# A change to a kernel

A Trainium2 kernel in raw Bass. Each change is traced through the code before it is run; then its result is given, and at the end why.

## The inputs

From the reference program:

~~~python
D_MODEL = 1024
BATCH = 1
SEQ = 256
DEPTH = 2
EPS = 1e-6
ROPE_THETA = 10000.0
D_FF = 2816
CONV_K = 4
BLOCK = 128
D_MIX = 2 * D_MODEL
SSD_WIDTH = D_MIX // 2
SSD_HEAD_DIM = 64
SSD_HEADS = SSD_WIDTH // SSD_HEAD_DIM
SSD_GROUPS = 2
SSD_STATE = 128
SSD_CONV_DIM = SSD_WIDTH + 2 * SSD_GROUPS * SSD_STATE
SSD_CHUNK = 128
ML_WIDTH = D_MIX - SSD_WIDTH
ML_HEADS = 4
ML_V_DIM = ML_WIDTH // ML_HEADS
ML_QK_DIM = ML_V_DIM // 2
ML_CHUNK = 128
HY_SPLITS = (SSD_WIDTH, SSD_CONV_DIM, SSD_HEADS, ML_HEADS * ML_QK_DIM, ML_HEADS * ML_QK_DIM,
             ML_WIDTH, ML_WIDTH, ML_HEADS, ML_HEADS)
HY_IN = sum(HY_SPLITS)
ATT_HEAD_DIM = 64
ATT_HEADS = D_MODEL // ATT_HEAD_DIM
IDX_HEADS = ATT_HEADS // 2
IDX_DIM = ATT_HEAD_DIM
TOPK_MAX = 256
SA_SPLITS = (ATT_HEADS * ATT_HEAD_DIM, ATT_HEAD_DIM, ATT_HEAD_DIM, IDX_HEADS * IDX_DIM, IDX_DIM, IDX_HEADS)
SA_IN = sum(SA_SPLITS)
N_EVEN = (DEPTH + 1) // 2
N_ODD = DEPTH // 2
GRID_W = 64
NA_HEADS = 8
NA_HEAD_DIM = 64
def setup_inputs(seed=0):
    out = dict(first_inputs(seed))
    for name, value in second_inputs(seed + 1).items():
        if name != "x":
            out[name + "_2"] = value
    return out
def setup_inputs(seed=0):
    import zlib
    import numpy as np
    out = dict(_drawn_inputs(seed))
    spreads = {}
    factors = {'hy_conv_b': 2.89,
     'hy_d_skip': 3.611,
     'hy_igate_bias': 64.0,
     'hy_mlstm_norm': 3.438,
     'sa_q_norm': 8.0,
     'sa_k_norm': 8.0,
     'na_q_norm_2': 8.0,
     'na_k_norm_2': 8.0,
     'na_rpb_2': 5.971,
     'gla_gf_up_2': 2.669,
     'gla_gf_bias_2': 22.546,
     'gla_gb_bias_2': 43.04,
     'gla_out_norm_2': 3.886,
     'mla_cq_norm_2': 8.0,
     'mla_ckv_norm_2': 8.0,
     'mla_q_norm_2': 8.0,
     'mla_k_norm_2': 8.0,
     'ffn2_norm_2': 2.696,
     'gla_gb_up_2': 8.0}
    for name, (base, spread) in spreads.items():
        noise = np.random.default_rng([zlib.crc32(name.encode()), seed]).standard_normal(out[name].shape)
        drawn = base * np.exp(spread * noise) if base else spread * noise
        out[name] = __import__('jax').numpy.asarray(drawn.astype(out[name].dtype))
    for name, factor in factors.items():
        out[name] = (out[name] * factor).astype(out[name].dtype)
    return out
~~~

## The kernel

This version passes the check below. Parts that the changes do not touch are left out, as marked.

~~~python
from contextlib import ExitStack
import concourse.bass as bass
import numpy as np
from concourse import mybir
F32 = mybir.dt.float32
F32R = mybir.dt.float32r
BF16 = mybir.dt.bfloat16
I32 = mybir.dt.int32
ALU = mybir.AluOpType
ACT = mybir.ActivationFunctionType
AX = mybir.AxisListType
P = 128
S = 256
TT = S // P
D = 1024
KD = D // P
FF = 2816
# ... lines 18 to 21 left out
SLOTS = 4
LEAD = 3
SLOT = 2048
COLS = 256
CHUNKS = FF // COLS
FF_K = FF // P
DOWN_KS = ((0, 8), (8, 16), (16, FF_K))
# ... lines 29 to 51 left out
SA_TILES = (4, 5, 6, 0, 1, 2, 3)
SA_W = [min(COLS, SA_IN - i * COLS) for i in SA_TILES]
# ... lines 54 to 77 left out
C_ID, C_CAUS_T, C_INV = 0, 128, 256
# ... lines 79 to 83 left out
FFN_PIECES = [SLOT] * FFN_UP + [COLS * (k1 - k0) for _ in range(4) for k0, k1 in DOWN_KS]
MIXER_PIECES = [[SLOT] * (6 + 4 + 12 + 8), [KD * w for w in SA_W] + [SLOT] * 4]
MIXER_PIECES += [[(k1 - k0) * 2 * Z_HALF for k0, k1 in Z_FIRST_KS] + [SLOT] * 2 + [2 * MLA_H * MLA_QK] + [SLOT] * 11
                 + [SLOT] * (3 * (4 + 2) + 4)] * 2
STAGES = 3 * len(MIXER_PIECES)
# ... lines 89 to 132 left out
        self.see, self.banks, self.piece = Tally(), Banks(), 0
# ... lines 134 to 139 left out
def two_blocks(nc, A, out):
    with ExitStack() as ctx:
# ... lines 142 to 145 left out
        xT = sb("xT", [P, KD, S])
        hT = sb("hT", [P, 2, KD, S], F32R)
        with ExitStack() as m:
            raw = sb("raw", [P, SLOTS, SLOT], where=m)
        part_lo = sb("part_lo", [P, SLOTS, SLOT], F32R)
        part_hi = sb("part_hi", [P, SLOTS, SLOT], F32R)
# ... lines 152 to 181 left out
        x_tok = squares[:, :].rearrange("p (a d) -> p a d", a=TT)
# ... lines 183 to 194 left out
        with ExitStack() as m:
            ff = sb("ff", [P, 2, FF_K, S], F32R, where=m)
# ... lines 197 to 288 left out
        raw_in = [sem(f"raw_in{i}") for i in range(SLOTS)]
# ... lines 290 to 293 left out
        piece_done = sem("piece_done")
# ... lines 295 to 318 left out
        out_done = sem("out_done")
# ... lines 320 to 322 left out
        down_low, down_added, first_full, first_ready = (
            sem("down_low_rows"), sem("down_added"), sem("last_pair_first_full"), sem("last_pair_first_ready"))
        out_full = sem("out_full")
        acc_full, acc_taken = sem("acc_full"), sem("acc_taken")
        x_ready, hT_hi, hT_ready = sem("x_ready"), sem("hT_hi"), sem("hT_ready")
# ... lines 328 to 339 left out
        x_token = sem("x_token")
# ... lines 341 to 346 left out
        steps = {n: sem(f"{n}_step") for n in ("pe", "act", "dve", "pool", "sp")}
        ident = const[:, C_ID:C_ID + P]
# ... lines 349 to 376 left out
        def load(t, src):
# ... lines 378 to 381 left out
            dst = raw[:, n % SLOTS, 0:k * src.shape[2]].rearrange("p (k c) -> p k c", k=k)
            t.e.dma_start(dst, src).then_inc(raw_in[n % SLOTS], 16)
# ... lines 384 to 391 left out
        def split_hi(t, n):
            if n < len(PIECES):
                size = PIECES[n]
                t.e.wait_ge(raw_in[n % SLOTS], 16 * (n // SLOTS + 1))
                t.e.activation(part_hi[:, n % SLOTS, 0:size], raw[:, n % SLOTS, 0:size], ACT.Copy).then_inc(hi_ready, 1)
        def split_lo(t, n):
            if n < len(PIECES):
                size = PIECES[n]
                t.e.wait_ge(hi_ready, n + 1)
                t.e.tensor_tensor(part_lo[:, n % SLOTS, 0:size], raw[:, n % SLOTS, 0:size],
                                  part_hi[:, n % SLOTS, 0:size].bitcast(F32), ALU.subtract).then_inc(lo_ready, 1)
# ... lines 403 to 408 left out
        def through(t):
            return SLOTS + t.piece
        def arrived(t):
# ... lines 412 to 414 left out
            return n % SLOTS
        def slot_cols(s, part, w=COLS):
            return parts[part][:, s, 0:KD * w].rearrange("p (k c) -> p k c", k=KD)
# ... lines 418 to 435 left out
        def ffn_sync(t, wg, wu, wd):
# ... lines 437 to 445 left out
                load_cols(t, wu, COLS * c)
            down = wd.rearrange("(k p) c -> p k c", p=P)
            for b in range(4):
                for k0, k1 in DOWN_KS:
                    load(t, down[:, k0:k1, b * COLS:(b + 1) * COLS])
        def up_banks(c, which):
            return (acc if c % 2 else bank)[:, 2 * which:2 * which + 2, :]
        def high_of(banks):
            return banks[:, :, 0:S]
        def low_of(banks):
            return banks[:, :, S:2 * S]
        def down_banks(b):
# ... lines 458 to 473 stand in the diff
            def narrow(f, ks):
                for k in ks:
                    if f == 0:
                        hi_k(k)
                    pe.matmul(up_banks(0, 0)[:, f, 0:S], slot_cols(s, 1)[:, k, f * P:(f + 1) * P], hT[:, 0, k, :],
                              start=(k == 0), stop=False, skip_group_check=True)
            def both(f, ks):
                for k in ks:
                    if f == 0:
                        both_k(k)
                    mm = pe.matmul(up_banks(0, 0)[:, f, :].rearrange("p (h s) -> p h s", h=2),
                                   slot_cols(s, 0)[:, k, f * P:(f + 1) * P], hT[:, :, k, :], start=False,
                                   stop=(k == KD - 1), skip_group_check=True)
                return mm
            for f in range(2):
                narrow(f, range(0, KD - 2))
                both(f, range(0, KD - 2))
            for k in (KD - 2, KD - 1):
                for f in range(2):
                    narrow(f, (k,))
# ... lines 494 to 496 left out
        def ffn_up_opening(t, hi_k, both_k):
            pe = t.e
            for g in range(2):
                ks = range(g * KD // 2, (g + 1) * KD // 2)
# ... lines 501 to 504 left out
                for f in range(2):
                    for k in ks:
                        if f == 0:
                            hi_k(k)
                        pe.matmul(up_banks(0, 0)[:, f, 0:S], slot_cols(0, 1)[:, k, f * P:(f + 1) * P], hT[:, 0, k, :],
                                  start=(k == 0), stop=False, skip_group_check=True)
                for k in ks:
                    both_k(k)
                    for f in range(2):
                        mm = pe.matmul(up_banks(0, 0)[:, f, :].rearrange("p (h s) -> p h s", h=2),
                                       slot_cols(0, 0)[:, k, f * P:(f + 1) * P], hT[:, :, k, :], start=False,
                                       stop=(k == KD - 1), skip_group_check=True)
            mm.then_inc(piece_done, 1)
        def down_tile(pe, rows_hl, moving, d, first, last, passes=PASSES):
            for g, w in passes:
                mm = pe.matmul(acc[:, d // 2, (d % 2) * S:(d % 2 + 1) * S], rows_hl(w)[:, d * P:(d + 1) * P], moving(g),
# ... lines 521 to 538 stand in the diff
            all_taken(t)
            if k == 0:
                ffn_up_opening(t, *hT_waits(t))
            else:
                ffn_up_first(t, arrived(t), *hT_waits(t))
            ffn_up(t, 0, arrived(t), 1, between=lambda: root_col_tensor(t, acc[:, 3, :]))
            done = CHUNKS * k
            for c in range(1, CHUNKS):
                for which in range(2):
                    s = arrived(t)
                    if c == 1 and which == 0:
                        pe.wait_ge(acc_taken, 4 * t.acc_uses)
                    if c == 1 and which == 1:
# ... lines 552 to 554 left out
                        root_row_tensor(t, bank[:, 3, :])
                    if c > 1:
                        pe.wait_ge(up_out if which else gate_out, done + c - 1)
                    if c == 2 and which == 1:
                        pe.wait_ge(root_row_ready, t.roots)
                    ffn_up(t, c, s, which)
            last_of_acc, last_of_bank = done + CHUNKS - 1, done + CHUNKS
            room = ((gate_out, last_of_acc), (gate_out, last_of_bank), (up_out, last_of_bank), (up_out, last_of_acc))
            for b in range(4):
                for j, (k0, k1) in enumerate(DOWN_KS):
                    s = arrived(t)
                    if j == 0:
                        pe.wait_ge(*room[b])
# ... lines 568 to 584 stand in the diff
            for c in range(CHUNKS):
                n = CHUNKS * k + c
                v = silu_gate[:, c % 2, :]
                act.wait_ge(piece_done, SLOTS + p + 2 * c + 1)
                if c:
                    act.wait_ge(gate_out, n)
                else:
                    act.wait_ge(sums_ready, 3 * (k // 2) + 2 * (k % 2) + 1)
                act.activation(low_rows[:, 0, :, :], low_of(up_banks(c, 0)), ACT.Copy).then_inc(gate_low, 1)
                next_hi(t)
                if c:
                    act.wait_ge(gate_scaled, n + 1)
                    act.activation(v, v, ACT.Silu).then_inc(silu_ready, 1)
                act.wait_ge(piece_done, SLOTS + p + 2 * c + 2)
                if c:
                    act.wait_ge(up_out, n)
                act.activation(low_rows[:, 1, :, :], low_of(up_banks(c, 1)), ACT.Copy).then_inc(up_low, 1)
# ... lines 602 to 612 left out
                act.activation(ff[:, 0, 2 * c:2 * c + 2, :], v.rearrange("p (f s) -> p f s", f=2), ACT.Copy)\
# ... lines 614 to 616 left out
        def ffn_down_scalar(t, at):
            act = t.e
            def high(k):
                act.activation(hT[:, 0, k, :], xT[:, k, :], ACT.Copy, scale=gain[:, at + k:at + k + 1]).then_inc(hT_hi, 1)
            def low_out(f0, f1):
                act.activation(down_rows[:, f0:f1, :], low_of(down_banks(b))[:, f0:f1, :], ACT.Copy).then_inc(down_low, 1)
            for b in range(4):
                next_hi(t)
                next_hi(t)
                if at is None and b:
                    x_out_scalar(t, b - 1)
                if b < 3:
                    act.wait_ge(piece_done, SLOTS + t.piece + 1)
                    low_out(0, 2)
                    next_hi(t)
                    act.wait_ge(x_ready, t.see(x_ready))
                    if at is not None:
# ... lines 634 to 646 stand in the diff
                if at is not None:
                    act.activation(square_rows[:, b, :, :], xT[:, 2 * b:2 * b + 2, :], ACT.Square).then_inc(x_squares, 1)
            next_hi(t)
# ... lines 650 to 658 stand in the diff
            for c in range(CHUNKS):
                n = CHUNKS * k + c
                v = silu_gate[:, c % 2, :].rearrange("p (f s) -> p f s", f=2)
                dve.wait_ge(piece_done, SLOTS + p + 2 * c + 1)
                dve.wait_ge(gate_low, n + 1)
                dve.tensor_tensor(v, high_of(up_banks(c, 0)), low_rows[:, 0, :, :], ALU.add).then_inc(gate_out, 1)
                if c == 0:
                    next_lo(t)
                    root_col_vector(t, acc[:, 3, :])
                else:
                    dve.wait_ge(gate_out, n + 1)
                    dve.tensor_tensor(v, v, root_rows(2), ALU.mult).then_inc(gate_scaled, 1)
                    next_lo(t)
                dve.wait_ge(piece_done, SLOTS + p + 2 * c + 2)
                dve.wait_ge(up_low, n + 1)
                dve.tensor_tensor(up_rows, high_of(up_banks(c, 1)), low_rows[:, 1, :, :], ALU.add).then_inc(up_out, 1)
# ... lines 675 to 686 left out
                dve.wait_ge(gated_hi, n + 1)
                dve.tensor_tensor(ff[:, 1, 2 * c:2 * c + 2, :], v, ff[:, 0, 2 * c:2 * c + 2, :].bitcast(F32), ALU.subtract)\
                    .then_inc(gated_ready, 1)
                if c == 1 and k == 0:
                    setup_vector(t)
        def ffn_down_vector(t, at):
            dve = t.e
            def added(k0, k1, sig):
                v, f0, f1 = xT[:, k0:k1, :], k0 % 2, k0 % 2 + k1 - k0
                dve.wait_ge(down_low, t.see(down_low))
                dve.scalar_tensor_tensor(v, high_of(down_banks(b))[:, f0:f1, :], 0.5, v, ALU.mult, ALU.add)\
                    .then_inc(down_added, 1)
# ... lines 699 to 704 stand in the diff
                                         hT[:, 0, k, :].bitcast(F32), ALU.mult, ALU.subtract).then_inc(hT_ready, 1)
            for b in range(4):
                next_lo(t)
                next_lo(t)
                if b < 3:
                    dve.wait_ge(piece_done, SLOTS + t.piece + 1)
                    added(2 * b, 2 * b + 2, x_ready)
                    next_lo(t)
                    if at is not None:
                        low(2 * b)
# ... lines 715 to 725 stand in the diff
                    dve.wait_ge(x_squares, t.see(x_squares))
                    if b:
                        t.link(dve.tensor_tensor(square_rows[:, 0, :, :], square_rows[:, 0, :, :], square_rows[:, b, :, :],
                                                 ALU.add))
            if at is not None:
                dve.tensor_tensor(sums[:, :], squares[:, 0:S], squares[:, S:2 * S], ALU.add).then_inc(sums_ready, 1)
            next_lo(t)
        def acc_is_free(t):
            t.e.wait_ge(acc_taken, 4 * t.acc_uses)
            t.e.wait_ge(root_row_ready, t.roots)
            t.acc_uses += 1
        def hT_waits(t):
# ... lines 738 to 745 left out
        def root_row_tensor(t, out):
            pe = t.e
            pe.wait_ge(root_col_ready, t.see(root_col_ready))
            for a in range(TT):
                mm = pe.matmul(out[:, a * P:(a + 1) * P], root_col[:, a:a + 1].to_broadcast([P, P]), ident,
# ... lines 751 to 753 left out
        def pre_scalar(t, at):
            act = t.e
            for b in range(4):
                act.wait_ge(x_ready, t.see(x_ready))
                for k in (2 * b, 2 * b + 1):
                    act.activation(hT[:, 0, k, :], xT[:, k, :], ACT.Copy, scale=gain[:, at + k:at + k + 1])\
                        .then_inc(hT_hi, 1)
            act.activation(squares[:, :], xT[:, :, :].rearrange("p k s -> p (k s)"), ACT.Square).then_inc(x_squares, 1)
# ... lines 762 to 768 left out
        def acc_filled(t, b, all_told=False):
            if b < 3 or all_told:
                t.e.wait_ge(acc_full, t.see(acc_full))
            else:
                t.e.wait_ge(piece_done, SLOTS + t.piece + 2)
        def add_vector(t, b, scale):
            dve = t.e
            acc_filled(t, b, scale is None)
            v = xT[:, 2 * b:2 * b + 2, :]
# ... lines 778 to 781 left out
            ins.then_inc(x_ready, 1)
            dve.wait_ge(x_ready, t.see(x_ready))
            dve.sem_inc(acc_taken, 1)
            t.see(acc_taken)
        def pre_vector(t, at, scale):
# ... lines 787 to 789 left out
            def low(b):
                dve.wait_ge(hT_hi, t.see(hT_hi, 2))
                for k in (2 * b, 2 * b + 1):
                    dve.scalar_tensor_tensor(hT[:, 1, k, :], xT[:, k, :], gain[:, at + k:at + k + 1],
                                             hT[:, 0, k, :].bitcast(F32), ALU.mult, ALU.subtract).then_inc(hT_ready, 1)
# ... lines 795 to 868 left out
        def flip_tensor(t, src, n, rows_out=P, order=None):
            pe, out = t.e, []
            pe.wait_ge(flip_src, t.see(flip_src))
            for k0 in range(0, n, 2):
                b = claim(t)
                out.append((taken[b], t.banks.uses[b]))
                for k in range(k0, min(k0 + 2, n)):
                    for a in range(TT):
                        o = (k - k0) * S + a * P
                        mm = pe.transpose(bank[0:rows_out, b, o:o + P], src(k, a), ident if order is None else order)
                mm.then_inc(full[b], 1)
            return out
        def flip_out(t, dst, n, scale, rows_out, mine):
            for k0 in range(0, n, 2):
# ... lines 883 to 886 left out
                ks = range(k0, min(k0 + 2, n))
                if not callable(scale):
                    parts = [(dst[0:rows_out, k0:k0 + len(ks), :],
                              bank[0:rows_out, b, 0:len(ks) * S].rearrange("p (k s) -> p k s", s=S), scale)]
                else:
                    parts = [(dst[0:rows_out, k, :], bank[0:rows_out, b, (k - k0) * S:(k - k0 + 1) * S], scale(k))
                             for k in ks]
# ... lines 894 to 939 left out
        def project_tensor(t, widths, feature_major=False, h_waits=None, root=False):
            pe = t.e
            for i, w in enumerate(widths):
                s = arrived(t)
                b = claim(t, by_piece=True)
                def product(a, k, p, q, first, last, both=False):
                    if feature_major:
                        return pe.matmul(bank[:, b, a * S:(a + 1) * S], slot_cols(s, q)[:, k, a * P:(a + 1) * P],
                                         hT[:, p, k, :], start=first, stop=last)
                    return pe.matmul(bank[:, b, a * COLS:a * COLS + w], hT[:, p, k, a * P:(a + 1) * P],
                                     slot_cols(s, q, w)[:, k, :], start=first, stop=last, skip_group_check=both)
                if h_waits:
                    for ks in (range(KD - 1), range(KD - 1, KD)):
                        for a in range(2):
                            for k in ks:
# ... lines 955 to 958 left out
                            for k in ks:
# ... lines 960 to 982 left out
        def pair_tensor(t, pair, g, s=None, parts=range(TT)):
# ... lines 984 to 986 left out
            for a in parts:
                for k in range(4):
                    for p, q in PASSES:
                        mm = pe.matmul(bank_of(pair[a]), hT[:, p, 4 * g + k, a * P:(a + 1) * P],
# ... lines 991 to 996 left out
        def pair_scalar(t, pair, dst, done, func=ACT.Copy, scale=root_col):
            for a in range(TT):
                if a == 0:
                    t.e.wait_ge(full[pair[0]], t.banks.filled[pair[0]])
                else:
                    t.e.wait_ge(piece_done, SLOTS + done)
# ... lines 1003 to 1070 left out
        def out_piece(t, actT, k0, first=False, last=False):
            pe = t.e
            s = arrived(t)
            for d in range(KD):
                for k in (k0, k0 + 1):
                    mm = down_tile(pe, lambda w: slot_rows(s, w)[:, k - k0, :], lambda g: actT[:, g, k, :], d,
                                   first and k == k0, last and k != k0)
# ... lines 1078 to 1080 left out
        def hybrid_tensor(t):
# ... lines 1082 to 1087 left out
            def gates(ks, passes):
                for k in ks:
                    for p, q in passes:
                        (low_k if q else hi_k)(k)
                        mm = pe.matmul(bank[0:GATES, b, 0:S], w_gates_s[:, p, k, :], hT[:, q, k, :],
# ... lines 1093 to 1109 left out
            for h in range(2):
                pe.wait_ge(hy_xs, h + 1)
                for c in range(TT):
                    b = claim(t)
                    for k in range(4):
                        mm = pe.transpose(bank[:, b, k * P:(k + 1) * P], conv[:, 4 * h + k, c * P:(c + 1) * P], ident)
                    mm.then_inc(full[b], 1)
            b = claim(t)
            for g in range(SSD_G):
                mm = pe.transpose(bank[:, b, g * P:(g + 1) * P], conv[:, 8 + g, 0:P], ident)
# ... lines 1120 to 1131 left out
            def spread(n, h):
                b = claim(t)
                for j in range(2):
                    pe.matmul(bank[:, b, j * S:(j + 1) * S], picks[:, h + j:h + j + 1].to_broadcast([P, P]),
                              split_rows[:, n, :], start=(j == 0), stop=False, skip_group_check=True)
                pe.matmul(bank_of(b).rearrange("p (k n) -> p k n", k=4), hy_ident[:, :], masks, start=False, stop=True,
                          skip_group_check=True).then_inc(full[b], 1)
# ... lines 1139 to 1192 left out
            for h in range(ML_H):
                mm = pe.transpose(bank[:, b, h * P:(h + 1) * P], mk[:, h, 0:P], ident)
# ... lines 1195 to 1240 left out
            def flip(src, made, ks=range(0, 8, 2)):
                written = []
                for k0 in ks:
                    made(k0)
                    b = claim(t)
                    for k in (k0, k0 + 1):
                        for a in range(TT):
                            o = (k - k0) * S + a * P
                            mm = pe.transpose(bank[:, b, o:o + P], src(k, a), ident)
# ... lines 1250 to 1257 left out
            for k0 in range(0, 8, 2):
                pe.wait_ge(*y_made[k0 // 2])
                out_piece(t, yT, k0, first=(k0 == 0))
# ... lines 1261 to 1263 left out
            for k0 in range(0, 8, 2):
                pe.wait_ge(*h_made[k0 // 2])
                out_piece(t, hT, k0, last=(k0 == 6))
        def hybrid_scalar(t):
# ... lines 1268 to 1293 left out
            def v_out(dst):
                b = t.banks.take(by_piece=True)
                act.wait_ge(piece_done, SLOTS + t.piece + 1)
# ... lines 1297 to 1404 left out
            split_flip_scalar(t, hT, 8, gain_col(G_ML))
            for _ in range(6):
                next_hi(t)
        def hybrid_vector(t):
# ... lines 1409 to 1423 left out
            def xbc_out(i, b, piece):
                dve.wait_ge(piece_done, SLOTS + piece)
# ... lines 1426 to 1437 left out
            first = []
            for _ in range(2):
                first.append(t.banks.take(by_piece=True))
                next_lo(t)
            dve.wait_ge(root_row_ready, t.see(root_row_ready))
            xbc_out(0, first[0], t.piece - 1)
# ... lines 1444 to 1449 left out
            xbc_out(1, first[1], t.piece)
# ... lines 1451 to 1563 left out
            k1 = qk_bank()
            weigh(7, spreads[7])
            qk_out(3, k1)
# ... lines 1567 to 1640 left out
            split_flip_vector(t, hT, 8, gain_col(G_ML), signal=False)
# ... lines 1642 to 1664 left out
        def out_row(t, s, k):
            pe = t.e
            for d in range(KD):
                if d == 0:
                    pe.wait_ge(sa_out_lo, k + 1)
                mm = down_tile(pe, lambda w: slot_rows(s, w)[:, k % 2, :], lambda g: hT[:, g, k, :], d, False, False)
            if k % 2:
                mm.then_inc(piece_done, 1)
        def out_row_first(t):
            pe = t.e
            s = t.piece % SLOTS
# ... lines 1676 to 1678 left out
            for d in late_first:
                if d == 0:
                    pe.wait_ge(sa_late_taken, 1)
                down_tile(pe, lambda w: slot_rows(s, w)[:, 0, :], lambda g: hT[:, g, 0, :], d, True, False,
                          ((0, 0), (1, 0)))
            arrived(t)
            for d in range(KD):
                down_tile(pe, lambda w: slot_rows(s, w)[:, 0, :], lambda g: hT[:, g, 0, :], d, False, False, ((0, 1),))
# ... lines 1687 to 1690 left out
        def out_rows_tail(t):
# ... lines 1692 to 1694 left out
            for d, k in order:
                if k == 7 and d == 0:
                    pe.wait_ge(sa_out_lo, SA_H // 2)
                mm = down_tile(pe, lambda w: slot_rows(s, w)[:, k - 6, :], lambda g: hT[:, g, k, :], d, False, k == KD - 1)
# ... lines 1699 to 1701 left out
        def sparse_tensor(t):
# ... lines 1703 to 1710 left out
            def half_piece(a):
                for k in range(KD):
                    for p, q in PASSES:
                        mm = pe.matmul(bank[:, tile_bank, a * COLS:(a + 1) * COLS], hT[:, p, k, a * P:(a + 1) * P],
                                       slot_cols(s, q)[:, k, :], start=(k == 0 and p + q == 0),
# ... lines 1716 to 1724 left out
            pe.matmul(acc[:, 2, 0:SA_ROW], sa_ident[:, :], sa_bias[:, :], start=True, stop=False, skip_group_check=True)
            pe.wait_ge(sa_diag_made, 1)
            def summed(heads):
                for h in heads:
                    pe.wait_ge(*made[h])
                    for a, o, n in SA_PARTS:
                        mm = pe.matmul(acc[:, 2, o:o + n], sa_diag[:, a, h, :], sa_index[:, h, o:o + n],
                                       start=False, stop=(h == SA_IH - 1), skip_group_check=True)
# ... lines 1733 to 1750 left out
            def flips(h):
# ... lines 1752 to 1754 left out
                for o in (0, P, 2 * P):
                    mm = pe.transpose(bank[:, flip_bank, o:o + P], sa_prob[:, h % 3, o:o + P], ident)
                mm.then_inc(sa_flip, 1)
            def values(n):
                if n:
                    pe.wait_ge(sa_out_lo, n)
                for st, o, m in ((0, 0, S), (1, S, P)):
                    for h in (2 * n, 2 * n + 1):
                        r = lo(h)
                        mm = pe.matmul(bank[r:r + 64, value_bank, st * P:S], sa[:, st, SA_V:SA_V + SA_D],
                                       sa_pT[:, h % 4, o:o + m], start=(st == 0), stop=(st == 1), skip_group_check=True)
# ... lines 1766 to 1773 left out
            for j in range(1, SA_H // 2 + 2):
# ... lines 1775 to 1782 left out
                if j == SA_H // 4 - 1:
                    pe.wait_ge(sa_late_turned, 2)
                    for k in range(4):
                        for a in range(TT):
                            o = (k % 2) * S + a * P
                            mm = pe.transpose(acc[:, k // 2, o:o + P], sa[:, a, (k + 4) * P:(k + 5) * P], ident)
# ... lines 1789 to 1831 left out
        def sparse_scalar(t):
            act = t.e
            tiles = [sa[:, :, i * COLS:i * COLS + w] for i, w in zip(SA_TILES, SA_W)]
# ... lines 1835 to 1837 left out
            def out_of(j, b=None):
# ... lines 1839 to 1841 left out
                act.wait_ge(piece_done, SLOTS + n0 + j + 1)
                for a in range(TT):
                    ins = act.activation(tiles[j][:, a, :], halves(b, SA_W[j])[:, a, :], ACT.Copy, scale=root_col[:, a:a + 1])
# ... lines 1845 to 1849 left out
            def diagonals(a):
                for h in range(SA_IH):
                    ins = act.activation(sa_diag[:, a, h, :], ident, ACT.Copy, scale=sa[:, a, SA_WI + h:SA_WI + h + 1])
# ... lines 1853 to 1863 left out
            first = out_of(3)
# ... lines 1865 to 1867 left out
            act.wait_ge(*first)
            squares_of(tiles[3], 0)
# ... lines 1870 to 1877 left out
            squares_of(tiles[4], 4).then_inc(squares_ready, 1)
            index_scalar(t, range(7, SA_IH))
            next_hi(t)
            act.activation(gated_room[:, 0:1], ident[:, 0:1], ACT.Ln, bias=1.0)
# ... lines 1882 to 1893 left out
            squares_of(tiles[5], 0).then_inc(sa_late_squares, 1)
# ... lines 1895 to 1914 left out
            for j in range(1, SA_H // 2 + 2):
# ... lines 1916 to 1919 left out
                if j == 1:
                    act.wait_ge(*last)
                    squares_of(tiles[6], 4).then_inc(sa_late_squares, 1)
# ... lines 1923 to 1925 left out
                if j > 1:
                    act.wait_ge(sa_value, j - 1)
                    act.activation(hT[:, 0, j - 2, :], bank[:, value_bank, 0:S], ACT.Copy).then_inc(sa_out_hi, 1)
# ... lines 1929 to 1942 left out
        def sparse_vector(t):
# ... lines 1944 to 1966 left out
            dve.tensor_scalar(sa_ident[:, :], ident, NEG, None, ALU.mult)
# ... lines 1968 to 1970 left out
            for n, (table, g) in enumerate(((cos, g_lo), (sin, g_hi), (sin, g_lo), (cos, g_hi))):
# ... lines 1972 to 1997 left out
            first = head_views(sa, 0, 8)
            b = t.banks.take(by_piece=True)
            dve.wait_ge(taken[b], t.banks.uses[b])
            turn(first, 8, gained, some=slice(0, 4))
# ... lines 2002 to 2007 left out
            turn(first, 8, gained, some=slice(4, 8))
            dve.wait_ge(squares_ready, t.see(squares_ready))
            joined(first, 8)
# ... lines 2011 to 2067 left out
            for j in range(SA_H // 2 + 2):
# ... lines 2069 to 2076 left out
                if j > 1:
                    dve.wait_ge(sa_out_hi, j - 1)
                    dve.tensor_tensor(hT[:, 1, j - 2, :], bank[:, value_bank, 0:S], hT[:, 0, j - 2, :].bitcast(F32),
# ... lines 2080 to 2088 left out
                for n, step in enumerate(LOW_STEPS):
# ... lines 2090 to 2092 left out
        def triple_sync(t, l):
# ... lines 2094 to 2097 left out
            for k0, k1 in Z_FIRST_KS:
                load(t, cols_of(w, Z_GL, 2 * Z_HALF)[:, k0:k1, :])
# ... lines 2100 to 2119 left out
        def flip_banks(t, src, n, rows_out=P, order=None):
            pe, made = t.e, []
            for k0 in range(0, n, 2):
                b = claim(t)
                for k in range(k0, min(k0 + 2, n)):
                    for a in range(TT):
                        o = (k - k0) * S + a * P
                        mm = pe.transpose(bank[0:rows_out, b, o:o + P], src(k, a), ident if order is None else order)
# ... lines 2128 to 2135 left out
        def branch_tensor(t, k0, second_half=None):
# ... lines 2137 to 2201 left out
        def na_tensor(t, l, pair):
# ... lines 2203 to 2234 left out
            for i in range(NA_H + 3):
# ... lines 2236 to 2246 left out
                if i >= 4 and i % 2 == 0:
# ... lines 2248 to 2251 left out
                    for st in range(TT):
                        for h in (h0, h0 + 1):
                            r = lo(h)
                            mm = pe.matmul(acc[r:r + 64, 3, 0:S], z[:, st, Z_NV + h * 64:Z_NV + (h + 1) * 64],
                                           soft_pT[:, h % 2, st * S:(st + 1) * S], start=(st == 0), stop=(st == TT - 1),
                                           skip_group_check=True)
# ... lines 2258 to 2385 left out
        def gla_tensor(t, l):
# ... lines 2387 to 2416 left out
            for parity in range(2):
                b = claim(t)
                r = 64 * parity
                for j in range(2):
                    h = 2 * j + parity
                    for a in range(TT):
                        o = (j * TT + a) * P
                        pe.matmul(bank[:, b, o:o + P], a_in[:, h, a, :], z[:, a, Z_GV + h * P:Z_GV + (h + 1) * P],
                                  start=True, stop=False, skip_group_check=True)
                        for d, c in (((0, 1), (1, 0), (1, 1)), ((0, 2), (0, 3), (1, 2)))[a]:
                            n = c - 1 if d == 0 else 2 - c
                            mm = pe.matmul(bank[64 * (c % 2):64 * (c % 2) + 64, b, o:o + P],
                                           ep[r:r + 64, d, j, c * 64:(c + 1) * 64], gst[r:r + 64, d, j, n, :],
                                           start=False, stop=False, skip_group_check=True)
# ... lines 2431 to 2462 left out
        def gla_vector(t, l):
# ... lines 2464 to 2466 left out
            for d in range(2):
# ... lines 2468 to 2470 left out
                for n in range(3):
                    c = n if d == 0 else 3 - n
                    for j in range(2):
                        o = (2 * j + n // 2) * P
                        added = bank[:, of_half[c % 2], o:o + P]
                        if n == 0:
                            ins = dve.tensor_copy(gst[:, d, j, 0, :], added)
                        else:
                            ins = dve.scalar_tensor_tensor(gst[:, d, j, n, :], gst[:, d, j, n - 1, :],
                                                           gdec[:, d, j, c:c + 1], added, ALU.mult, ALU.add)
# ... lines 2481 to 2515 left out
        def mla_tensor(t, l, go_made):
# ... lines 2517 to 2530 left out
            for i in range(MLA_H + 3):
                if i < MLA_H and i % 2 == 0:
                    pair = []
                    for h in (i, i + 1):
                        b = claim(t)
                        pair.append(b)
                        for a in range(TT):
                            pe.matmul(bank[:, b, a * S:(a + 1) * S], lqT[:, h, a * P:(a + 1) * P], lkT[:, h, :],
                                      start=(a == 0), stop=False, skip_group_check=True)
                    for a in range(TT):
                        for h, b in zip((i, i + 1), pair):
                            r = 64 * (h % 2)
                            mm = pe.matmul(bank[:, b, a * S:(a + 1) * S], lqrT[r:r + 64, h // 2, a * P:(a + 1) * P],
                                           lkrT[r:r + 64, h // 2, :], start=False, stop=True, skip_group_check=True)
# ... lines 2545 to 2548 left out
                if 0 <= h < MLA_H:
                    pe.wait_ge(mla_norm, MLA_H * l + h + 1)
                    b = claim(t)
                    for st in range(TT):
                        for a in range(TT):
                            o = st * S + a * P
                            mm = pe.transpose(bank[:, b, o:o + P], soft[:, h % 3, a, st * P:(st + 1) * P], ident)
# ... lines 2556 to 2570 left out
        def mla_scalar(t, l):
            act = t.e
            pair = None
            def fill(i):
# ... lines 2575 to 2579 left out
                elif i < 5:
# ... lines 2581 to 2654 left out
        def triple_tensor(t, l):
# ... lines 2656 to 2659 left out
            first = [claim(t, by_piece=(j == 3)) for j in range(4)]
            for n, (k0, k1) in enumerate(Z_FIRST_KS):
                s = arrived(t)
                for j, b in enumerate(first):
                    a, c = j // 2, j % 2 * Z_HALF
                    for k in range(k0, k1):
                        for p, q in PASSES:
                            if j == 0:
                                (low_k if p else hi_k)(k)
                            mm = pe.matmul(bank[:, b, 0:Z_HALF], hT[:, p, k, a * P:(a + 1) * P],
                                           slot_part(s, q, k1 - k0, 2 * Z_HALF)[:, k - k0, c:c + Z_HALF],
                                           start=(k == 0 and p + q == 0), stop=(k == KD - 1 and p == 1))
                    if k1 == KD and j < 3:
# ... lines 2673 to 2679 left out
            for b in first:
# ... lines 2681 to 2684 left out
            for d in range(2):
                for a in range(TT):
                    mm = pe.transpose(acc[0:16, 1, d * S + a * P:d * S + (a + 1) * P],
                                      z[:, a, Z_GL + 16 * d:Z_GL + 16 * d + 16], ident)
# ... lines 2689 to 2697 left out
            for i, n in enumerate((3, 4)):
# ... lines 2699 to 2736 left out
            def flip_mix(half):
                pe.wait_ge(mix_ready, t.see(mix_ready))
                for k0 in (4 * half, 4 * half + 2):
                    b = claim(t)
                    for k in (k0, k0 + 1):
                        for a in range(TT):
                            mm = pe.transpose(bank[:, b, (k - k0) * S + a * P:(k - k0) * S + (a + 1) * P],
                                              mix[:, a, k * P:(k + 1) * P], ident)
                    mm.then_inc(full[b], 1)
                    banks.append(evicted(t, b))
            def out_tile(s, d, k, passes=PASSES):
                return down_tile(pe, lambda w: slot_rows(s, w)[:, k % 2, :], lambda g: hT[:, g, k, :], d, k == 0,
# ... lines 2749 to 2778 left out
        def triple_scalar(t, l):
            act = t.e
            first = [t.banks.take(by_piece=(j == 3)) for j in range(4)]
# ... lines 2782 to 2784 left out
            for j, b in enumerate(first):
# ... lines 2786 to 2788 left out
                else:
                    act.wait_ge(piece_done, SLOTS + t.piece + 1)
                act.activation(z[:, a, o:o + Z_HALF], bank[:, b, 0:Z_HALF], ACT.Copy, scale=root_col[:, a:a + 1])\
                    .then_inc(taken[b], 1)
            for b in first:
# ... lines 2794 to 2812 left out
            for i, n in enumerate((3, 4)):
# ... lines 2814 to 2873 left out
            for k0 in range(0, KD, 2):
# ... lines 2875 to 2877 left out
                act.activation(hT[:, 0, k0:k0 + 2, :], halves(b), ACT.Copy, scale=0.5).then_inc(mix_hi, 1)
# ... lines 2879 to 2882 left out
        def triple_vector(t, l):
# ... lines 2884 to 2908 left out
            for at, table in zip((R_MQ, R_MK), tables):
                lo, hi = (rows[:, at + P + n:at + P + n + 32].unsqueeze(1).to_broadcast([P, TT, 32]) for n in (0, 32))
                for n, (c, g) in enumerate(((cos, lo), (sin, hi), (sin, lo), (cos, hi))):
# ... lines 2912 to 2936 left out
            def turn(lo, hi, table, out_lo, out_hi, tmp):
                for n, v in enumerate((lo, hi, lo, hi)):
# ... lines 2939 to 2989 left out
            for k0 in range(0, KD, 2):
# ... lines 2991 to 2995 left out
                dve.scalar_tensor_tensor(hT[:, 1, k0:k0 + 2, :], halves(b), 0.5, hT[:, 0, k0:k0 + 2, :].bitcast(F32),
# ... lines 2997 to 3019 left out
        def setup_vector(t):
# ... lines 3021 to 3024 left out
            dve.tensor_copy(hy_ident[:, :], ident)
# ... lines 3026 to 3041 left out
            t.link(dve.scalar_tensor_tensor(rope_t[:, 1, :], ang, np.pi / 2, rope_t[:, 1, :], ALU.add, ALU.add))
            pi_in = 3.1415925
            t.link(dve.tensor_scalar(rope_t[:, 0:2, :], rope_t[:, 0:2, :], pi_in, -pi_in, ALU.min, ALU.max))
            dve.sem_inc(to_act, 1)
        block = ctx.enter_context(nc.Block())
        @block.sync
        def _(sp):
            t = Thread(sp, steps["sp"])
            for half in range(2):
                c = slice(half * 512, (half + 1) * 512)
                sp.dma_start(x_tok[:, :, c], A["x"][0].rearrange("(a p) d -> p a d", p=P)[:, :, c]).then_inc(x_in[half], 16)
            for n in range(4):
# ... lines 3054 to 3064 stand in the diff
            smalls.append((dst, src))
        at = 0
        for name in ("ffn_norm", "mix_norm", "ffn1_norm_2", "mix_norm_2", "ffn2_norm_2"):
            v = A[name].rearrange("l i (k p) -> (l i k) p", p=P) if len(A[name].shape) == 3 else \
                A[name].rearrange("l (k p) -> (l k) p", p=P)
            small(gain_rows[at:at + v.shape[0], 0, :], v)
            at += v.shape[0]
        at = 0
        for v in (A["hy_conv_w"][0].rearrange("t (k p) -> (t k) p", p=P),
                  A["hy_conv_b"].rearrange("l (k p) -> (l k) p", p=P),
                  A["hy_ssd_norm"].rearrange("l (k p) -> (l k) p", p=P),
                  A["hy_mlstm_norm"].rearrange("l (k p) -> (l k) p", p=P),
# ... lines 3077 to 3101 left out
        def _(act):
            t = Thread(act, steps["act"])
            act.dma_start(ident, A["constants"][:, 0:P]).then_inc(ident_in, 16)
# ... lines 3105 to 3108 left out
            for b in range(4):
                act.wait_ge(x_ready, t.see(x_ready))
                for k in (2 * b, 2 * b + 1):
                    act.activation(hT[:, 0, k, :], xT[:, k, :], ACT.Copy, scale=gain[:, k:k + 1]).then_inc(hT_hi, 1)
# ... lines 3113 to 3115 left out
            act.activation(squares[:, :], xT[:, :, :].rearrange("p k s -> p (k s)"), ACT.Square).then_inc(x_squares, 1)
# ... lines 3117 to 3125 left out
        def _(pool):
# ... lines 3127 to 3134 left out
            pool.wait_ge(piece_done, SLOTS + len(FFN_PIECES) + len(MIXER_PIECES[0]) - 7)
# ... lines 3136 to 3138 left out
            def layer_rows(l):
                for d, v in enumerate((A["gla_gf_bias_2"], A["gla_gb_bias_2"])):
# ... lines 3141 to 3143 left out
                for d, v in enumerate((A["gla_gf_up_2"], A["gla_gb_up_2"])):
# ... lines 3145 to 3147 left out
            def pieces_through(n):
                return SLOTS + sum(len(FFN_PIECES) + len(m) for m in MIXER_PIECES[:n + 1]) + n * len(FFN_PIECES)
# ... lines 3150 to 3186 left out
        def _(dve):
# ... lines 3188 to 3199 left out
            def low_part(k):
                if k % 2 == 0:
                    dve.wait_ge(hT_hi, t.see(hT_hi, 2))
                dve.scalar_tensor_tensor(hT[:, 1, k, :], xT[:, k, :], gain[:, k:k + 1], hT[:, 0, k, :].bitcast(F32),
# ... lines 3204 to 3229 left out
        def _(pe):
            t = Thread(pe, steps["pe"])
            t.acc_uses = t.roots = 0
            pe.sem_inc(piece_done, SLOTS)
            pe.wait_ge(setup_v, 1)
            pe.wait_ge(ident_in, 16)
            for c in range(4):
# ... lines 3237 to 3243 left out
                for k in (2 * c, 2 * c + 1):
                    for a in range(TT):
                        mm = pe.transpose(acc[:, c, (k % 2) * S + a * P:(k % 2) * S + (a + 1) * P],
                                          x_tok[:, a, k * P:(k + 1) * P], ident)
# ... lines 3248 to 3276 left out
~~~

## The check

Each version is built for the chip and then run in the instruction-level simulator with its race detector on. The run must end, and the outputs must be finite and agree with the reference within bounds. A version can fail by a data race, a semaphore race, a deadlock, NaN or inf, wrong values, a read of memory that it has not written, or a refusal by the build. The simulator fills memory that was never written with NaN and refuses most reads of bytes that still belong to an earlier tile.

## Change 1, to the kernel above

~~~diff
--- before.py
+++ after.py
@@ -458,16 +458,29 @@
             return (acc, bank, bank, acc)[b][:, (0, 0, 2, 2)[b]:(2, 2, 4, 4)[b], :]
         def ffn_up(t, c, s, which, between=None):
             pe = t.e
-            for f in range(2):
-                b = up_banks(c, which)[:, f, :]
-                for k in range(KD):
-                    pe.matmul(b.rearrange("p (h s) -> p h s", h=2), slot_cols(s, 0)[:, k, f * P:(f + 1) * P],
-                              hT[:, :, k, :], start=(k == 0), stop=False, skip_group_check=True)
-                for k in range(KD):
-                    mm = pe.matmul(b[:, 0:S], slot_cols(s, 1)[:, k, f * P:(f + 1) * P], hT[:, 0, k, :],
-                                   start=False, stop=(k == KD - 1), skip_group_check=True)
-                if between and f == 0:
+            tiles = up_banks(c, which)
+            narrow_first = False
+            def wide(first):
+                for f in range(2):
+                    for k in range(KD):
+                        mm = pe.matmul(tiles[:, f, :].rearrange("p (h s) -> p h s", h=2),
+                                       slot_cols(s, 0)[:, k, f * P:(f + 1) * P], hT[:, :, k, :], start=(first and k == 0),
+                                       stop=(not first and k == KD - 1), skip_group_check=True)
+                return mm
+            def narrow(first):
+                for f in range(2):
+                    for k in range(KD):
+                        mm = pe.matmul(tiles[:, f, 0:S], slot_cols(s, 1)[:, k, f * P:(f + 1) * P], hT[:, 0, k, :],
+                                       start=(first and k == 0), stop=(not first and k == KD - 1), skip_group_check=True)
+                return mm
+            if narrow_first:
+                narrow(True)
+                mm = wide(False)
+            else:
+                wide(True)
+                if between:
                     between()
+                mm = narrow(False)
             mm.then_inc(piece_done, 1)
         def ffn_up_first(t, s, hi_k, both_k):
             pe = t.e
@@ -521,18 +534,36 @@
                                start=(first and d % 2 == 0 and g + w == 0), stop=(last and g == 1),
                                skip_group_check=True)
             return mm
-        def ffn_down(t, k, b, s, ks, on_first=None):
+        def ffn_down(t, b, s, k0, k1, split_end):
             pe = t.e
-            for f in range(2):
-                out = down_banks(b)[:, f, :]
-                for i in ks:
-                    pe.matmul(out.rearrange("p (h s) -> p h s", h=2), slot_cols(s, 0)[:, i - ks.start, f * P:(f + 1) * P],
-                              ff[:, :, i, :], start=(i == 0), stop=False, skip_group_check=True)
-                for i in ks:
-                    mm = pe.matmul(out[:, 0:S], slot_cols(s, 1)[:, i - ks.start, f * P:(f + 1) * P], ff[:, 0, i, :],
-                                   start=False, stop=(i == FF_K - 1), skip_group_check=True)
-                if on_first and f == 0:
-                    on_first(mm)
+            tiles = down_banks(b)
+            narrow_first = False
+            def wide(f, first):
+                for k in range(k0, k1):
+                    mm = pe.matmul(tiles[:, f, :].rearrange("p (h s) -> p h s", h=2),
+                                   slot_cols(s, 0)[:, k - k0, f * P:(f + 1) * P], ff[:, :, k, :], start=(first and k == 0),
+                                   stop=(not first and k == FF_K - 1), skip_group_check=True)
+                return mm
+            def narrow(f, first):
+                for k in range(k0, k1):
+                    mm = pe.matmul(tiles[:, f, 0:S], slot_cols(s, 1)[:, k - k0, f * P:(f + 1) * P], ff[:, 0, k, :],
+                                   start=(first and k == 0), stop=(not first and k == FF_K - 1), skip_group_check=True)
+                return mm
+            if split_end:
+                wide(0, True)
+                narrow(0, False).then_inc(first_full, 1)
+                wide(1, True)
+                mm = narrow(1, False)
+            elif narrow_first:
+                narrow(0, True)
+                narrow(1, True)
+                wide(0, False)
+                mm = wide(1, False)
+            else:
+                wide(0, True)
+                wide(1, True)
+                narrow(0, False)
+                mm = narrow(1, False)
             mm.then_inc(piece_done, 1)
         def ffn_tensor(t, k):
             pe = t.e
@@ -568,17 +599,21 @@
                     if b == 0:
                         pe.wait_ge(gated_ready, done + (k1 + 1) // 2)
                     split_end = b == 3 and j == len(DOWN_KS) - 1
-                    ffn_down(t, k, b, s, range(k0, k1), (lambda mm: mm.then_inc(first_full, 1)) if split_end else None)
+                    ffn_down(t, b, s, k0, k1, split_end)
                     if k == 7 and b and j == 0:
                         out_flip_tensor(t, b - 1)
         def out_flip_tensor(t, b):
             pe = t.e
-            pe.wait_ge(x_ready, 4 * STAGES + b + 1)
-            for a in range(TT):
-                for k in range(2):
+            for k in range(2):
+                if b == 3 and k == 0:
+                    pe.wait_ge(first_ready, STAGES + 1)
+                else:
+                    pe.wait_ge(x_ready, 4 * STAGES + b + 1)
+                for a in range(TT):
                     mm = pe.transpose(down_banks(b)[:, 0, a * S + k * P:a * S + (k + 1) * P],
                                       xT[:, 2 * b + k, a * P:(a + 1) * P], ident)
-            mm.then_inc(out_full, 1)
+                if b == 3 or k:
+                    mm.then_inc(out_full, 1)
         def ffn_scalar(t, k):
             act = t.e
             p = t.piece
@@ -634,13 +669,9 @@
                         high(2 * b)
                         high(2 * b + 1)
                 else:
-                    act.wait_ge(first_full, t.see(first_full))
-                    low_out(0, 1)
+                    act.wait_ge(first_ready, t.see(first_ready))
                     if at is not None:
-                        act.wait_ge(first_ready, t.see(first_ready))
                         high(2 * b)
-                    act.wait_ge(piece_done, SLOTS + t.piece + 1)
-                    low_out(1, 2)
                     act.wait_ge(x_ready, t.see(x_ready))
                     if at is not None:
                         high(2 * b + 1)
@@ -650,9 +681,10 @@
             if at is None:
                 x_out_scalar(t, 3)
         def x_out_scalar(t, b):
-            t.e.wait_ge(out_full, b + 1)
-            t.e.activation(x_tok[:, :, b * S:(b + 1) * S], down_banks(b)[:, 0, :].rearrange("p (a c) -> p a c", a=TT),
-                           ACT.Copy).then_inc(x_token, 1)
+            tiles = down_banks(b)[:, 0, :].rearrange("p (a c) -> p a c", a=TT)
+            for c, w in ((0, P), (P, P)) if b == 3 else ((0, S),):
+                t.e.wait_ge(out_full, b + 1 + c // P)
+                t.e.activation(x_tok[:, :, b * S + c:b * S + c + w], tiles[:, :, c:c + w], ACT.Copy).then_inc(x_token, 1)
         def ffn_vector(t, k):
             dve = t.e
             p = t.piece
@@ -699,6 +731,12 @@
                 dve.wait_ge(down_added, t.see(down_added))
                 dve.scalar_tensor_tensor(v, down_rows[:, f0:f1, :], 0.5, v, ALU.mult, ALU.add).then_inc(sig, 1)
                 dve.wait_ge(sig, t.see(sig))
+            def both_added(f, sig):
+                v = xT[:, 2 * b + f, :]
+                dve.scalar_tensor_tensor(v, low_of(down_banks(b))[:, f, :], 0.5, v, ALU.mult, ALU.add).then_inc(down_added, 1)
+                dve.wait_ge(down_added, t.see(down_added))
+                dve.scalar_tensor_tensor(v, high_of(down_banks(b))[:, f, :], 0.5, v, ALU.mult, ALU.add).then_inc(sig, 1)
+                dve.wait_ge(sig, t.see(sig))
             def low(k):
                 dve.wait_ge(hT_hi, t.see(hT_hi))
                 dve.scalar_tensor_tensor(hT[:, 1, k, :], xT[:, k, :], gain[:, at + k:at + k + 1],
@@ -715,11 +753,11 @@
                         low(2 * b + 1)
                 else:
                     dve.wait_ge(first_full, t.see(first_full))
-                    added(2 * b, 2 * b + 1, first_ready)
+                    both_added(0, first_ready)
                     if at is not None:
                         low(2 * b)
                     dve.wait_ge(piece_done, SLOTS + t.piece + 1)
-                    added(2 * b + 1, 2 * b + 2, x_ready)
+                    both_added(1, x_ready)
                     if at is not None:
                         low(2 * b + 1)
                 if at is not None:
@@ -3054,11 +3092,11 @@
                 ffn_sync(t, *FFNS[2 * n][:3])
                 MIXERS[n][1](t, *MIXERS[n][5])
                 ffn_sync(t, *FFNS[2 * n + 1][:3])
-            for b in range(4):
-                sp.wait_ge(x_token, b + 1)
-                sp.dma_start(out[0].rearrange("(a p) d -> p a d", p=P)[:, :, b * S:(b + 1) * S],
-                             x_tok[:, :, b * S:(b + 1) * S]).then_inc(out_done, 16)
-            sp.wait_ge(out_done, 64)
+            for n, (c, w) in enumerate(((0, S), (S, S), (2 * S, S), (3 * S, P), (3 * S + P, P))):
+                sp.wait_ge(x_token, n + 1)
+                sp.dma_start(out[0].rearrange("(a p) d -> p a d", p=P)[:, :, c:c + w],
+                             x_tok[:, :, c:c + w]).then_inc(out_done, 16)
+            sp.wait_ge(out_done, 80)
         SA_LATER, LAYER_LATER = 3, 6
         smalls = []
         def small(dst, src):
~~~

### Trace

1. The diff in order.
 - `ffn_up`: the matmul order becomes wide f=0, wide f=1, `between`, narrow f=0, narrow f=1, over the two banks of `up_banks`.
 - `ffn_down`: the same order, with a `split_end` arm that increments `first_full` after f=0.
 - `ffn_tensor`: the new call arguments.
 - `out_flip_tensor`: k becomes the outer loop; for b=3, k=0 waits on `first_ready` at `STAGES + 1`, and each k increments `out_full`.
 - `ffn_down_scalar`, b=3: both `low_out` calls and the waits on `first_full` and `piece_done` go; the `first_ready` wait becomes unconditional.
 - `x_out_scalar`: b=3 goes out in two halves of 128 columns.
 - `ffn_down_vector`, b=3: `both_added` reads low and high rows straight from PSUM.
 - Sync: five output DMAs, `out_done` to 80.

2. `ffn_up`. Do the interleaved groups spoil each other's accumulation bits? For c=0, which=1 the tiles are `bank[:, 2:4, :]`, one 2 KiB bank per f. Wide f=0, k=0 has start and clears only bank 2; wide f=1, k=0 clears only bank 3. Each wide matmul writes 512 columns, and the narrow ones add into columns 0:256 with start False. Per the Trainium skill's PSUM page, a first matmul clears bits in its own bank, so two open groups in two banks are independent. `between` writes `acc[:, 3, :]`, which is neither bank. Stop falls on narrow k=7 for each f. The sums are the same as before.

3. `ffn_down`. First piece: k0=0, k1=8, start at k=0 for each f. Middle piece: 8 to 16, no start even though `first` is True, because k is never 0. Last piece: 16 to 22, stop at k=21. Weight index `k - k0` runs 0 to 5, as before. In `split_end` f=0 finishes with `first_full` and f=1 with `piece_done`, one of each per FFN. Nothing changes in count.

4. `both_added`. For b=3, `down_banks(3)` is `acc[:, 2:4, :]`. After `first_full`, DVE reads bank 2 while PE writes bank 3. Each instruction has one PSUM tensor input and one SBUF input, which is legal. The first writes xT[6] and increments `down_added`; DVE waits for it, then adds the high half and increments `sig`. For f=1 `piece_done` is awaited first. ScalarE no longer reads these banks.

5. Does the removal of `low_out` upset `down_low`? ScalarE now increments it at b=0,1,2, three per FFN; `added` is called at b=0,1,2 and sees three. Before it was five and five. `down_added`: three from `added`, two from `both_added`, each followed by a see. Balanced.

6. ScalarE at b=3 dropped its `piece_done` wait. It still waits for `first_ready` before `high(6)` and `x_ready` before `high(7)`. But `high(6)` overwrites hT[:, 0, 6], which `ffn_down` does not read (it reads `ff`). That access is ordered by the earlier `piece_done` waits, since all `ffn_up` matmuls precede the down ones.

7. `x_ready` at the output flip. `MIXER_PIECES` has 2 entries, then one list times 2, so 4; `STAGES` = 12. The initial load gives 4 increments and each stage 4 more, so before the last FFN the value is 4 + 11*4 = 48 = `4 * STAGES`. Last FFN: b=0,1,2 give 49, 50, 51; `both_added(1, x_ready)` gives 52. `4 * STAGES + b + 1` for b=3 is 52. That wait is met.

8. `first_ready` at the output flip: can it reach `STAGES + 1` = 13? The printed increment is `both_added(0, first_ready)`, once per `ffn_down_vector`, only at b=3. The FFN index ends at k=7 (`if k == 7 and b and j == 0`), and sync runs two FFNs for each of 4 mixers, so 8 FFNs. The value after FFN 0 is 1, after FFN 3 it is 4, after FFN 7 it is 8.

9. Could mixers or the start add the rest? `add_vector` does `ins.then_inc(x_ready, 1)` on a whole pair; `pre_scalar` waits only on `x_ready` for both k of each pair; so does the opening loop in `act`. The ScalarE count `t.see(first_ready)` in `ffn_down_scalar` advances by one per FFN. If mixers also incremented the semaphore, that ScalarE wait in FFN 2 would be short by the mixer increments unless ScalarE saw them elsewhere. Lines 778 to 781 and 762 to 768 are left out, but the printed producers and consumers are consistent with one per FFN. Even one increment per stage would reach only 12, short of 13 unless the initial load also counted.

10. Who is held? For b=3, k=0 PE executes `pe.wait_ge(first_ready, 13)` with the value at most 8, after all FFN work. PE never issues the transposes, so `out_full` stays at 3. ScalarE in `x_out_scalar(t, 3)` waits for `out_full` ≥ 4. `x_token` stays at 3, so sync waits for 4 on its fourth DMA. The call for b=3 is in left-out lines, but `x_out_scalar(t, 3)` needs its increments either way. Three engines stand for ever.

11. `x_out_scalar`, b=3, if that wait were met: after `out_full` = 4 ScalarE reads `tiles[:, :, 0:128]` in acc bank 2. PE, after `x_ready` = 52, writes k=1 at columns 128:256 and 384:512 of the same bank 2. No wait makes PE stay behind the ScalarE read. The columns are disjoint, yet the skill's PSUM page says that two engines in one bank and quadrant collide even on disjoint columns. This is a second fault, a possible bank conflict, but it lies behind the blocked wait.

12. Output columns: the slices (0,256), (256,256), (512,256), (768,128), (896,128) cover 1024; `x_token` 1 to 5 matches three plus two; 5*16 = 80. Transposes for (k, a) land at a*256 + k*128, which `(a c)` reads back as column k*128 of token tile a. Values would be right.

13. Weighing: the `first_ready` target of 13 against 8 increments holds on every schedule and comes before the bank conflict of step 11, whose accesses are never issued. The numeric order changes are harmless. The forecast is a hang at the last output flip.

Verdict before the run: it deadlocks (chance of passing: 4 in 100).

### Result

The version deadlocked.

~~~text
DeadlockException: Deadlock detected!
simulate(): machine quiescent with 15 timeline(s) still parked — deadlock:
  Core 0: PE is stuck at I-23439 (Matmult, kernel.py:613): last_pair_first_ready (Sem188) is 8 and must be >= 13. Everything found on this core that adds to it has run; DVE I-8389 (TensorScalarPtr, kernel.py:738) is the last in program order.
  Core 0: PL is stuck at I-23458 (EventSemaphore): barrier_Pool_Activation_PE_DVE_SP_gather (Sem96) is 1 and must be >= 4. ACT I-23449 (Drain, just after kernel.py:687) would add 1, but comes 3 instructions after I-3671, where ACT is stuck; 2 more instructions would add to it.
  Core 0: DVE is stuck at I-23454 (EventSemaphore, just after kernel.py:738): barrier_Pool_Activation_PE_DVE_SP_release (Sem97) is 0 and must be >= 1. PL I-23459 (EventSema
~~~

## Trying a fix

Step 8 found this fault: PE's line reports `first_ready` at 8 against the 13 of `STAGES + 1`. The target must count FFNs, `2 * len(MIXER_PIECES)` = 8. Step 11's shared bank, exposed next, is mended by giving k=1 of b=3 its own bank.

~~~diff
--- before.py
+++ after.py
@@ -607,9 +607,9 @@
             for k in range(2):
                 if b == 3 and k == 0:
-                    pe.wait_ge(first_ready, STAGES + 1)
+                    pe.wait_ge(first_ready, 2 * len(MIXER_PIECES))
                 else:
                     pe.wait_ge(x_ready, 4 * STAGES + b + 1)
                 for a in range(TT):
-                    mm = pe.transpose(down_banks(b)[:, 0, a * S + k * P:a * S + (k + 1) * P],
+                    mm = pe.transpose(down_banks(b)[:, k if b == 3 else 0, a * S + k * P:a * S + (k + 1) * P],
                                       xT[:, 2 * b + k, a * P:(a + 1) * P], ident)
                 if b == 3 or k:
@@ -682,6 +682,6 @@
                 x_out_scalar(t, 3)
         def x_out_scalar(t, b):
-            tiles = down_banks(b)[:, 0, :].rearrange("p (a c) -> p a c", a=TT)
             for c, w in ((0, P), (P, P)) if b == 3 else ((0, S),):
+                tiles = down_banks(b)[:, c // P, :].rearrange("p (a c) -> p a c", a=TT)
                 t.e.wait_ge(out_full, b + 1 + c // P)
                 t.e.activation(x_tok[:, :, b * S + c:b * S + c + w], tiles[:, :, c:c + w], ACT.Copy).then_inc(x_token, 1)
~~~

The eighth `first_ready` increment releases PE after DVE has read acc bank 2 and written xT[6]. The k=1 transposes go to bank 3 only after `x_ready` reaches 52, when DVE has finished there, so ScalarE reads bank 2 undisturbed. `out_full` reaches 5, `x_token` 5 and `out_done` 80. The remaining risk is a fault in the output tail, which the deadlock kept from running; a pass is likely. Chance of passing: 88 in 100.

The patched version passed the check.

The run confirms that the eighth increment meets the wait, that the output tail ends and that its values are right. The patch cures the fault and gives up nothing of the change: the early k=0 transposes and the two output halves stay. The hunks that move k=1 of b=3 to bank 3 were not tested alone, so the run does not prove their need, and the patched version was not run on a chip.

## Why change 1 failed

The deciding rule is counting in the code: a wait's target must be a value that its own semaphore reaches. `first_ready` counts FFNs, while `STAGES` also counts mixers. The old kernel was protected because the output flip waited only on `x_ready` at `4 * STAGES + b + 1`, and that semaphore does advance in every stage. A chip would hang as well, since the missing increments do not exist there either.

The trace in hindsight. The verdict was right. Step 8 decided it, and the message settles step 9's doubt about left-out increments by mixers or the opening.

Step 10 is false in "Three engines stand for ever": the message shows Pool and DVE parked besides PE and ACT, so at least four engines are confirmed. The step also rested on a left-out call of `out_flip_tensor` for b=3, which the stuck PE wait confirms.

Step 4's "ScalarE no longer reads these banks" is too wide: it holds for the sums in `ffn_down_scalar`, but `x_out_scalar(t, 3)` still reads `down_banks(3)[:, 0, :]`, as step 11 says.

Step 11's second fault, PE writing acc bank 2 while ScalarE may read it, was never run. The patched version does not have it: k=1 of b=3 goes to bank 3, and ScalarE reads that bank only after the fifth `out_full` increment.

To carry over. When a wait moves to another semaphore, recount its target from those of that semaphore's own increments that do not themselves depend on the wait; a constant that counts all stages does not fit a semaphore incremented only in FFNs.
